# A change to a kernel

A Trainium2 kernel in raw Bass. Each change is traced through the code before it is run; then its result is given, and at the end why.

## The inputs

From the reference program:

~~~python
D_MODEL = 1024
BATCH = 1
SEQ = 256
DEPTH = 2
GRID_W = 64
CTX_LEN = 256
HEAD_DIM = 64
ROPE_BASE = 10000.0
NORM_EPS = 1e-6
GN_EPS = 1e-5
NEG_INF = -1e30
NA_HEADS = D_MODEL // HEAD_DIM // 2
NA_ROWS = 8
NA_COLS = 16
RET_HEADS = D_MODEL // HEAD_DIM // 2
RET_CHUNK = 128
W_A = NA_HEADS * HEAD_DIM
W_B = RET_HEADS * HEAD_DIM
AB_SPLITS = (W_A, 2 * W_A, 3 * W_A, 3 * W_A + W_B, 3 * W_A + 2 * W_B, 3 * W_A + 3 * W_B)
AB_IN = 3 * W_A + 4 * W_B
AB_OUT = W_A + W_B
SWA_Q_HEADS = D_MODEL // HEAD_DIM
SWA_KV_HEADS = 4
SWA_WINDOW = 128
SWA_Q_W = SWA_Q_HEADS * HEAD_DIM
SWA_KV_W = SWA_KV_HEADS * HEAD_DIM
SWA_IN = SWA_Q_W + 2 * SWA_KV_W
SWA_OUT = SWA_Q_W
PEER_HEADS = 8
PEER_KEYS = 128
PEER_EXPERTS = PEER_KEYS * PEER_KEYS
PEER_TOPK = 16
PEER_QDIM = 256
PEER_BLOCK = 128
kernel_name = 'hybrid_na_retention_swa_peer'
_drawn_inputs = setup_inputs
def setup_inputs(seed: int = 0) -> dict:
    key = jax.random.key(seed)
    ks = jax.random.split(key, 24)
    f32 = jnp.float32
    n_even = (DEPTH + 1) // 2
    n_odd = DEPTH // 2
    nrm = lambda k, shape, s: jax.random.normal(k, shape, f32) * s
    base_decay = jnp.log(-jnp.log1p(-jnp.power(2.0, -5.0 - jnp.arange(RET_HEADS, dtype=f32))))
    return {
        'x': nrm(ks[0], (BATCH, SEQ, D_MODEL), 1.0),
        'c': nrm(ks[1], (BATCH, D_MODEL), 1.0),
        'ctx': nrm(ks[2], (BATCH, CTX_LEN, D_MODEL), 1.0),
        'c_ctx': nrm(ks[3], (D_MODEL,), 1.0),
        'mod_w': nrm(ks[4], (DEPTH, D_MODEL, 6 * D_MODEL), D_MODEL ** -0.5),
        'mod_b': nrm(ks[5], (DEPTH, 6 * D_MODEL), 0.02),
        'norm1_g': 1.0 + nrm(ks[6], (DEPTH, D_MODEL), 0.02),
        'norm2_g': 1.0 + nrm(ks[7], (DEPTH, D_MODEL), 0.02),
        'ab_w_in': nrm(ks[8], (n_even, D_MODEL, AB_IN), D_MODEL ** -0.5),
        'ab_w_out': nrm(ks[9], (n_even, AB_OUT, D_MODEL), AB_OUT ** -0.5),
        'na_q_norm': 1.0 + nrm(ks[10], (n_even, HEAD_DIM), 0.02),
        'na_k_norm': 1.0 + nrm(ks[11], (n_even, HEAD_DIM), 0.02),
        'na_rpb': nrm(ks[12], (n_even, NA_HEADS, 2 * NA_ROWS - 1, 2 * NA_COLS - 1), 0.1),
        'ret_log_decay': base_decay[None, None, :] + nrm(ks[13], (n_even, 2, RET_HEADS), 0.05),
        'swa_w_in': nrm(ks[14], (n_odd, D_MODEL, SWA_IN), D_MODEL ** -0.5),
        'swa_w_out': nrm(ks[15], (n_odd, SWA_OUT, D_MODEL), SWA_OUT ** -0.5),
        'swa_q_norm': 1.0 + nrm(ks[16], (n_odd, HEAD_DIM), 0.02),
        'swa_k_norm': 1.0 + nrm(ks[17], (n_odd, HEAD_DIM), 0.02),
        'swa_sink': nrm(ks[18], (n_odd, SWA_Q_HEADS), 0.5),
        'peer_w_q': nrm(ks[19], (DEPTH, D_MODEL, PEER_HEADS * PEER_QDIM), D_MODEL ** -0.5),
        'peer_sub_keys': nrm(ks[20], (DEPTH, PEER_HEADS, 2, PEER_KEYS, PEER_QDIM // 2), (PEER_QDIM // 2) ** -0.5),
        'peer_u': nrm(ks[21], (DEPTH, PEER_EXPERTS, D_MODEL), D_MODEL ** -0.5),
        'peer_v': nrm(ks[22], (DEPTH, PEER_EXPERTS, D_MODEL), 0.5),
    }
def setup_inputs(seed=0):
    import zlib
    import numpy as np
    out = dict(_drawn_inputs(seed))
    spreads = {}
    factors = {'na_q_norm': 5.492,
     'na_k_norm': 4.765,
     'na_rpb': 3.386,
     'swa_q_norm': 8.0,
     'swa_k_norm': 8.0,
     'swa_sink': 8.0}
    for name, (base, spread) in spreads.items():
        noise = np.random.default_rng([zlib.crc32(name.encode()), seed]).standard_normal(out[name].shape)
        drawn = base * np.exp(spread * noise) if base else spread * noise
        out[name] = __import__('jax').numpy.asarray(drawn.astype(out[name].dtype))
    for name, factor in factors.items():
        out[name] = (out[name] * factor).astype(out[name].dtype)
    return out
~~~

## The kernel

This version passes the check below. Parts that the changes do not touch are left out, as marked.

~~~python
from contextlib import ExitStack
import numpy as np
import concourse.bass as bass
from concourse import mybir
ALU = mybir.AluOpType
ACT = mybir.ActivationFunctionType
AX = mybir.AxisListType.X
F32 = mybir.dt.float32
U32 = mybir.dt.uint32
P = 128
D = 1024
KC = D // P
TOK = 256
NT = 2 * TOK // P
HD = 64
# ... lines 16 to 18 left out
NEG = -1e30
LOWEST = -3.4e38
HEADS0 = 8
HEADS1, KV1 = 16, 4
BLK = 512
NW = 3
PH = 8
TOPK = 16
NU = 6
NV = 6
# ... lines 29 to 34 stand in the diff
T_IOTA = T_DIST + 2 * TOK
T_PERM = T_IOTA + TOPK
T_SUM4 = T_PERM + P
T_MASK = T_SUM4 + 2
T_END = T_MASK + 7 * P
def constant_table():
# ... lines 41 to 46 left out
    rope = np.concatenate([np.cos(ang), -np.sin(ang), np.sin(ang)], axis=1)
    t[:, T_ROPE:T_DIST] = rope.reshape(2, P, 96).transpose(1, 0, 2).reshape(P, 192)
# ... lines 49 to 56 stand in the diff
    t[8 * (n // 32) + 32 * (n // 8 % 4) + n % 8, T_PERM + n] = 1.0
    return t
# ... lines 59 to 71 left out
    total, at, out = sum(costs), 0.0, []
# ... lines 73 to 76 left out
def backbone(nc, a, out):
    with ExitStack() as ctx:
        def sb(name, shape, dt=F32):
            return ctx.enter_context(nc.sbuf_tensor(name, shape, dt))
        def sem(name):
            return ctx.enter_context(nc.semaphore(name))
        PASS = [(0, [2, 3]), (0, [0, 1]), (1, [0]), (1, [1])]
        NORM = [(0, [2, 3]), (0, [0, 1]), (1, [2, 3]), (1, [0]), (1, [1])]
        KIND0 = ["q", "k", "v", "rq", "rk", "rv", "gate"]
        UNITS, U_OF = [], []
        for l, tl in NORM:
            a0 = len(UNITS)
            if l == 0:
# ... lines 90 to 106 stand in the diff
        RET = [0, HEADS0, 3 * HEADS0]
        RMS = {k: n for n, k in enumerate([("n1", 0), ("n2", 0), ("n1", 1), ("n2", 1), ("n1", 2), ("n1", 3),
                                           ("n1", 4), ("n2", 2), ("n2", 3)])}
        ROW = {k: n for n, k in enumerate([(p, w) for p in range(4) for w in ("g1", "g2", "A2", "sh2")
                                           if (p, w) != (3, "g2")])}
        VEC = {"g1": 2, "sh2": 3, "A2": 4, "g2": 5}
        X = sb("resid", [P, NT, D])
        W = sb("wring", [P, NW, 2048])
        G2 = sb("g2_rows", [P, 2, D])
        TB = sb("table", [P, T_MASK])
        VC = sb("vec_cols", [P, P])
        MC = [sb(f"mod_cols{l}", [P, 48, 2]) for l in range(2)]
        SC = sb("silu_c", [P, KC, 32])
        gains = sb("gains", [P, 4, HD])
        LG = sb("log_gamma", [P, 4, 16])
# ... lines 122 to 127 stand in the diff
        TOPI = sb("top_idx", [P, 3, 16, TOPK], U32)
        IDX = sb("idx", [P, NR, TOPK], U32)
        BEST = sb("best", [P, NR, TOPK])
        EXPS = sb("exps", [P, NR, TOPK])
        EZ = sb("exp_sum", [P, 3, NR])
# ... lines 133 to 141 left out
        H2 = sb("h2", [P, 3, D])
        AR = sb("arena", [P, 18432])
        PS = ctx.enter_context(nc.psum_tensor("ps", [P, 8, 512], F32))
        ident = TB[:, T_ID:T_ID + P]
        perm = TB[:, T_PERM:T_SUM4]
        def view(a0, n, pattern, **k):
            return AR[:, a0:a0 + n].rearrange(pattern, **k)
        QA = view(0, 2048, "p (w c n) -> p w c n", w=2, c=4)
        KA = view(2048, 4096, "p (w c n) -> p w c n", w=2, c=4)
        VA = view(6144, 4096, "p (w t n) -> p w t n", w=2, t=NT)
        SK = view(0, 2048, "p (h n) -> p h n", h=16)
        K1T = view(2048, 2048, "p (c n) -> p c n", c=4)
        V1 = view(4096, 1024, "p (t n) -> p t n", t=NT)
        MASK = AR[:, 5120:5120 + 7 * P]
        Q1T = view(6144, 2048, "p (t c n) -> p t c n", t=2, c=8)
        O = view(10240, 2048, "p (t n) -> p t n", t=2)
        XN = O
        HT = view(12288, 2048, "p (k n) -> p k n", k=KC)
        M0 = 14336
# ... lines 161 to 163 left out
        PB = view(M0, 1024, "p (b n) -> p b n", b=2)
        PT = view(M0 + 1024, 1024, "p (b k n) -> p b k n", b=2, k=4)
        NB = view(M0 + 2048, 2048, "p (b t n) -> p b t n", b=2, t=2)
        ST = view(M0, 2048, "p (b w n) -> p b w n", b=2, w=2)
# ... lines 168 to 176 stand in the diff
            return PS[:, 6 if l == 0 and b >= 4 else b % 2, :]
        def MT(l):
            return PS[:, 7 if l == 0 else 5, :]
        QTB = view(M0, 512, "p (b n) -> p b n", b=2)
        ld_tab, ld_x, ld_row, ld_g = sem("ld_tab"), sem("ld_x"), sem("ld_row"), sem("ld_g")
        setup_t, setup_sc, sc_zero, dv = sem("setup_t"), sem("setup_sc"), sem("sc_zero"), sem("dve_chain")
        ld_mask = sem("ld_mask")
# ... lines 184 to 186 left out
        row_mm, row_ev = sem("row_mm"), sem("row_ev")
        n_ms, n_rt, n_rs = sem("n_ms"), sem("n_rt"), sem("n_rs")
        n1_xn, n1_tr, n1_ev = sem("n1_xn"), sem("n1_tr"), sem("n1_ev")
        pr_half, pr_mm, pr_free, pr_sq, pr_ms = sem("pr_half"), sem("pr_mm"), sem("pr_free"), sem("pr_sq"), sem("pr_ms")
# ... lines 191 to 196 stand in the diff
        op_tr, op_ev, op_half, op_mm, op_x = sem("op_tr"), sem("op_ev"), sem("op_half"), sem("op_mm"), sem("op_x")
        sk_in, n2_h, n2_tr, n2_ev = sem("sk_in"), sem("n2_h"), sem("n2_tr"), sem("n2_ev")
        pq_mm, pq_ev, ps_mm, tp_done = sem("pq_mm"), sem("pq_ev"), sem("ps_mm"), sem("tp_done")
# ... lines 200 to 204 left out
        v_used, tile_added, st_out = sem("v_used"), sem("tile_added"), sem("st_out")
        blocks = []
        def group(kind, l, n, b, split, freed):
            for half in range(2):
                blocks.append(((kind, n, b, half), kind, l, b, split, half, freed[half]))
        for n in range(4):
            group("mod", 0, 0, n, "K", [(mod_mm, 2 * n + 1), (mod_mm, 2 * n + 2)])
        def in_groups(j):
# ... lines 213 to 219 stand in the diff
                group("out", PASS[p][0], p, b, "K", [(op_half, o0 + nt * (b + 1)), (op_mm, o0 + nt * (b + 1))])
# ... lines 221 to 228 left out
        for n in range(12):
            group("mod", 1, 1, n, "K", [(mod_mm, 24 + 2 * n + 1), (mod_mm, 24 + 2 * n + 2)])
# ... lines 231 to 236 stand in the diff
            n = place[key]
            eng.wait_ge(w_in[n % NW], 16 * (n // NW + 1))
            return W[:, n % NW, :]
        def c_norm(j):
            return [2.0] + [0.5 * len(NORM[j][1])] * 4
# ... lines 242 to 249 stand in the diff
        def c_out(p):
            nt = len(PASS[p][1])
            return [1.8] + [0.5] * (2 * nt) + [6.8] * (2 * nt)
        def c_prep(p):
            nt = len(PASS[p][1])
            return [1.8] * 3 + [2.5] + [0.5] * (4 * nt) + [1.95 * nt] * 16 + [0.5]
        def table_of(*parts):
            out = {}
            for costs, first, last in parts:
                for s in spread(costs, first, last):
                    out[s] = out.get(s, 0) + 1
# ... lines 261 to 272 stand in the diff
                yield from s
# ... lines 274 to 283 left out
        def steps_at(T0, slot, steps):
            for _ in range(BESIDE[T0].get(slot, 0)):
                next(steps)
# ... lines 287 to 344 left out
        def _(pe):
            def turn(dst, src, n=P):
                return nc.tensor.transpose(dst, src, ident[0:n, 0:n])
            def ada(l, blocks_of_ada):
                for b in blocks_of_ada:
                    if l == 0 and b >= 5:
                        pe.wait_ge(mod_row, b)
                    for half in range(2):
                        w = w_wait(pe, ("mod", l, b, half)).rearrange("p (k n) -> p k n", n=512)
                        for q in range(4):
                            mm = nc.tensor.matmul(MP(l, b)[32 * q:32 * q + 32, :], SC[:, 4 * half + q, :], w[:, q, :],
                                                  start=half == 0, stop=half == 1, skip_group_check=True)
                        mm.then_inc(mod_mm, 1)
                        if half == 0 and b > blocks_of_ada[0]:
                            mod_turn(l, b - 1)
                        yield
                mod_turn(l, blocks_of_ada[-1])
                yield
# ... lines 363 to 371 left out
            def row(p, which):
                l, tl = PASS[p]
                c, v, n = tl[0] // 2, VEC[which], ROW[p, which]
                pe.wait_ge(mc_done, l + 2)
                if n:
                    pe.wait_ge(row_ev, n)
                for k in range(KC):
                    mm = nc.tensor.matmul(PS[:, 4 + k // 4, (k % 4) * P:(k % 4 + 1) * P],
                                          MC[l][:, v * KC + k, c:c + 1].broadcast_to([P, P]), ident, start=True, stop=True)
                mm.then_inc(row_mm, 1)
            def norm1(j):
                yield
                tl = NORM[j][1]
                nt = len(tl)
# ... lines 386 to 391 stand in the diff
                        pe.wait_ge(n1_ev, u - 1)
                    for kk in range(2):
                        for e in range(nt):
                            mm = turn(PS[:, 2 + m % 2, (kk * nt + e) * P:(kk * nt + e + 1) * P],
                                      XN[:, tl[e] % 2, (2 * m + kk) * P:(2 * m + kk + 1) * P])
                    mm.then_inc(n1_tr, 1)
# ... lines 398 to 407 stand in the diff
                        if u >= 3:
                            pe.wait_ge(pr_free, u - 2)
# ... lines 410 to 416 left out
                    if m >= u0 and UNITS[m][3] in TURNED:
                        n = turned[m]
                        pe.wait_ge(pr_qn, n + 1)
                        if n >= 2:
                            pe.wait_ge(pr_ev, n - 1)
                        for c in range(4):
# ... lines 423 to 471 stand in the diff
                        for c, kt in enumerate(kts):
                            val = VA[:, 0, kt, h * HD:(h + 1) * HD] if l == 0 else V1[:, kt, (h // 4) * HD:(h // 4 + 1) * HD]
# ... lines 474 to 479 stand in the diff
                pe.wait_ge(at_o, I_OF[p][1])
                pe.wait_ge(at_exp, I_OF[p][1])
# ... lines 482 to 506 left out
            def outp(p):
                l, tl = PASS[p]
# ... lines 509 to 516 stand in the diff
                    if n >= 2:
# ... lines 518 to 523 left out
                for u in range(2 * nt):
# ... lines 525 to 527 left out
                    for half in range(2):
# ... lines 529 to 532 left out
                        mm.then_inc((op_half, op_mm)[half], 1)
                    yield
            def prep(p):
# ... lines 536 to 542 stand in the diff
                pe.wait_ge(op_x, 2 * (t0 + nt))
# ... lines 544 to 603 left out
            turn(PS[:, 7, 0:16], W[0:16, 2, P:2 * P], 16).then_inc(setup_t, 1)
            pe.wait_ge(setup_sc, 1)
            for _ in chain(ada(0, range(4)), norm1(0), proj(0), beside(chain(attn(0), ret(0)), ada(0, range(4, 12))), outp(0)):
# ... lines 607 to 617 stand in the diff
                act.dma_start(NB[:, h % 2, :, 0:TOK], a["nab"][h].rearrange("(t p) n -> p t n", p=P)).then_inc(nb_in[h % 2], 16)
            def root(which, n, tl):
                act.wait_ge(n_ms, RMS[which, n] + 1)
                lo, hi = tl[0], tl[-1] + 1
                nc.scalar.activation(st[:, 2, lo:hi], st[:, 1, lo:hi], ACT.Sqrt).then_inc(n_rt, 1)
            def ada(l, bs):
                for b in bs:
                    yield
                    act.wait_ge(mod_mm, 24 * l + 2 * b + 2)
                    if b >= 2:
                        act.wait_ge(mod_tr, 12 * l + b - 1)
                    nc.scalar.activation(MR(l, b), MP(l, b), ACT.Copy).then_inc(mod_row, 1)
                    yield
                yield
            def norm1(j):
                l, tl = NORM[j]
                root("n1", j, tl)
                act.wait_ge(n_rs, RMS["n1", j] + 1)
                for t in tl:
                    nc.scalar.activation(XN[:, t % 2, :], X[:, t, :], ACT.Copy, scale=st[:, 3, t:t + 1]).then_inc(n1_xn, 1)
                yield
                for m in range(4):
# ... lines 640 to 645 stand in the diff
                        wd = 256 if UNITS[u][3] == "kv" else 512
                        act.wait_ge(pr_mm, u + 1)
# ... lines 648 to 658 left out
                    if m >= u0 and UNITS[m][3] in TURNED:
# ... lines 660 to 663 left out
                        if l == 0:
# ... lines 665 to 700 stand in the diff
                act.wait_ge(lg_done, 1)
# ... lines 702 to 722 left out
            def outp(p):
                l, tl = PASS[p]
                nt, t0 = len(tl), T_OF[p]
                yield
                for n in range(2 * nt):
                    t, q = tl[n // 2], n % 2
                    act.wait_ge(op_tr, 2 * t0 + n + 1)
                    if n == 0 and p < 3:
                        act.dma_start(SK, a["subk"][l]).then_inc(sk_in, 16)
                    nc.scalar.activation(HT[:, 4 * q:4 * q + 4, (t % 2) * P:(t % 2 + 1) * P],
                                         PS[:, 2 + n % 2, :].rearrange("p (c n) -> p c n", c=4), ACT.Copy).then_inc(op_ev, 1)
                    yield
                for u in range(2 * nt):
                    yield
# ... lines 737 to 777 left out
            def gathers(T0, T1_, steps):
                exps(8 * T0)
                exps(8 * T0 + 1)
                for slot in range(S1 * T0, S1 * T1_ + LAG):
                    if slot % TOPK == 0 and S1 * T0 < slot <= S1 * T1_:
# ... lines 783 to 789 stand in the diff
                    if slot % TOPK == 4 and 8 * T0 + 2 <= g < 8 * T1_:
                        exps(g)
                assert next(steps, "end") == "end"
# ... lines 793 to 802 left out
            nc.scalar.activation(LG[:, 0, :], LG[:, 3, :], ACT.Exp).then_inc(lg_e, 1)
            act.wait_ge(ld_x, 32)
            for _ in chain(ada(0, range(4)), norm1(0), proj(0), beside(chain(attn(0), ret(0)), ada(0, range(4, 12))), outp(0)):
# ... lines 806 to 816 stand in the diff
            def link(ins):
                count[0] += 1
                ins.then_inc(dv, 1)
                v.wait_ge(dv, count[0])
# ... lines 821 to 830 left out
            def row(dst, p, which):
                n = ROW[p, which]
                v.wait_ge(row_mm, n + 1)
                nc.vector.tensor_copy(dst, PS[:, 4:6, :].rearrange("p b n -> p (b n)")).then_inc(row_ev, 1)
# ... lines 835 to 846 left out
            def ada(l, bs):
                for _ in range(2 * len(bs)):
                    yield
                mod_cols(l, bs[0], bs[-1] + 1)
                yield
# ... lines 852 to 881 left out
            def heads(x):
                return x.rearrange("p (h d) -> p h d", d=HD)
# ... lines 884 to 894 left out
            def part_b(u):
# ... lines 896 to 941 left out
                for e in range(2):
                    if t < 2:
                        ins = nc.vector.tensor_tensor(q4[:, :, e, :], heads(T1[:, 0:256]), heads(T2[:, 0:256]), ALU.add)
                    else:
                        ins = nc.vector.tensor_copy(q4[:, :, e, :], heads(base))
# ... lines 947 to 967 stand in the diff
                            ins = nc.vector.tensor_reduce(neg_max, PS[:, i % 2, 0:nk], AX, ALU.max, negate=True)
                        else:
                            if i - 2 >= i0:
                                v.wait_ge(at_tr, i - 1)
                            if l == 0:
# ... lines 973 to 985 stand in the diff
                        nc.vector.tensor_copy(PT[:, m % 2, 0:nk // P, :], PS[:, 2 + m % 2, 0:nk].rearrange("p (k n) -> p k n", n=P))\
                          .then_inc(at_pT, 1)
                    if i - 2 >= i0:
# ... lines 989 to 1000 stand in the diff
                if n >= 1:
# ... lines 1002 to 1005 left out
            def ret(p):
# ... lines 1007 to 1039 left out
                for t in range(2):
                    oc = heads(OC[:, t, :])
                    link(nc.vector.tensor_tensor(oc, oc, gst[:, 3, t, :].unsqueeze(2).broadcast_to([P, 8, HD]), ALU.mult))
                    nc.vector.tensor_tensor(O[:, t, 512:1024], OC[:, t, :], O[:, t, 512:1024], ALU.mult).then_inc(rt_o, 1)
                v.wait_ge(rt_o, 2 * p + 2)
                yield
# ... lines 1046 to 1053 stand in the diff
                v.wait_ge(row_ev, ROW[p, "g1"] + 1)
                for u in range(2 * nt):
# ... lines 1056 to 1076 stand in the diff
                    v.wait_ge(u_dot, S1 * (t0 + nt - 3))
                rms("n2", p, tl, lambda t: H2[:, (t0 + tl.index(t)) % 3, :])
# ... lines 1079 to 1086 stand in the diff
                    yield
                for hp in range(17):
# ... lines 1089 to 1161 left out
            def add_tile(T):
# ... lines 1163 to 1170 left out
                ins.then_inc(tile_added, 1)
                v.wait_ge(tile_added, T + 1)
            def gathers(T0, T1_, steps):
# ... lines 1174 to 1180 stand in the diff
                        add_tile(slot // S1 - 1)
                    if slot >= S1 * T1_:
# ... lines 1183 to 1207 left out
            mod_cols(0, 0, 4)
            for _ in chain(n0, proj(0), beside(chain(attn(0), ret(0)), ada(0, range(4, 12))), outp(0)):
# ... lines 1210 to 1220 stand in the diff
def kernel(**inputs):
# ... lines 1222 to 1244 left out
~~~

## The check

Each version is built for the chip and then run in the instruction-level simulator with its race detector on. The run must end, and the outputs must be finite and agree with the reference within bounds. A version can fail by a data race, a semaphore race, a deadlock, NaN or inf, wrong values, a read of memory that it has not written, or a refusal by the build. The simulator fills memory that was never written with NaN and refuses most reads of bytes that still belong to an earlier tile. The race detector takes semaphore waits and drains, with what follows from them, as order. Queue order serves between TensorE's matmuls and transposes, except in the row-tile case below; on another engine it does not order a compute instruction's write after an earlier compute instruction's read, whatever the distance. It also counts as data races, when nothing orders them, two engines on one PSUM bank and 32-partition quadrant, reads included; two matmuls from different row tiles of one tiling mode into one bank and quadrant; and two Pool instructions in which different Q7 cores both read or both write the same 16 partitions, the cores being counted from each operand's start partition. A wait on an engine's compute instruction covers its earlier compute instructions. Most reads of SBUF or PSUM bytes last written under another tensor's name are refused, padding included.

## Change 1, to the kernel above

~~~diff
--- before.py
+++ after.py
@@ -29,6 +29,7 @@
 NR = 4
 PAIR = 2 * TOPK
 LAG = PAIR + 4
+ACT_AFTER, DVE_AFTER = 1, 2
 T_ID = 0
 T_ROPE = T_ID + P
 T_DIST = T_ROPE + 2 * 96
@@ -49,8 +50,8 @@
     i, j = np.arange(TOK)[None, :], np.arange(TOK)[:, None]
     t[:, T_DIST:T_DIST + 2 * TOK] = (i - j).reshape(2, P, TOK).transpose(1, 0, 2).reshape(P, 2 * TOK)
     out = np.abs(i - j) > WINDOW
-    t[:, T_MASK:T_MASK + P] = np.where(out, NEG, 0.0)[P:, :P]
-    t[:, T_MASK + 4 * P:T_MASK + 5 * P] = np.where(out, NEG, 0.0)[:P, P:]
+    t[:, T_MASK + 2 * P:T_MASK + 3 * P] = np.where(out, NEG, 0.0)[P:, :P]
+    t[:, T_MASK + 6 * P:T_END] = np.where(out, NEG, 0.0)[:P, P:]
     t[:, T_IOTA:T_PERM] = np.arange(TOPK)
     t[:, T_SUM4:T_MASK] = np.arange(P)[:, None] % 32 == np.arange(2)
     n = np.arange(P)
@@ -90,17 +91,23 @@
                 UNITS += [(0, g, t, k) for g, k in enumerate(KIND0) for t in tl]
             else:
                 UNITS += [(1, 2, t, "kv") for t in tl]
-                if tl[0] < 2:
-                    UNITS += [(1, g, t, "q") for g in range(2) for t in tl]
+                if tl[0] == 0:
+                    UNITS += [(1, g, 0, "q") for g in range(2)]
             U_OF.append((a0, len(UNITS)))
+        UNITS += [(1, g, 1, "q") for g in range(2)]
+        U_OF.append((U_OF[-1][1], len(UNITS)))
         NORMED, TURNED = ("q", "k", "kv"), ("q", "k", "kv", "rq", "rk")
         normed = [sum(u[3] in NORMED for u in UNITS[:n]) for n in range(len(UNITS) + 1)]
         turned = [sum(u[3] in TURNED for u in UNITS[:n]) for n in range(len(UNITS) + 1)]
         ITEMS, I_OF = [], []
-        for l, tl in PASS:
+        for l, heads_of, tl in ((0, HEADS0, [2, 3]), (0, HEADS0, [0, 1]), (1, HEADS1, [0]), (1, KV1, [0]), (1, HEADS1, [1])):
             a0 = len(ITEMS)
-            ITEMS += [(l, h, t) for h in range((HEADS0, HEADS1)[l]) for t in tl]
+            ITEMS += [(l, h, t) for h in range(heads_of) for t in tl]
             I_OF.append((a0, len(ITEMS)))
+        EARLY, LATE = 2, 3
+        LAST_I = [I_OF[n][1] for n in (0, 1, LATE, 4)]
+        J_OF = [0, 1, 3, 4, 5]
+        KEYS1 = [2, 3, 0, 1]
         XN_OF = np.cumsum([0] + [len(tl) for _, tl in NORM]).tolist()
         T_OF = np.cumsum([0] + [len(tl) for _, tl in PASS]).tolist()
         TILE = [(l, t) for l, tl in PASS for t in tl]
@@ -122,6 +129,7 @@
         sink = sb("sink", [P, 2, HEADS1])
         st = sb("stats", [P, 4, NT])
         sums = sb("sums", [P, 3, 16])
+        late = sb("late_sums", [P, 4, 16])
         gst = sb("gn_stats", [P, 4, 2, 8])
         nst = sb("unit_stats", [P, 2, 3, 8])
         TOPV = sb("top_vals", [P, 3, 16, TOPK])
@@ -168,9 +176,10 @@
         DC = view(M0 + 2048, 1024, "p (w n) -> p w n", w=2)
         DT = view(M0 + 3072, 1024, "p (w n) -> p w n", w=2)
         OC = view(M0, 1024, "p (t n) -> p t n", t=2)
-        G1 = AR[:, M0:M0 + 1024]
+        G1 = [AR[:, M0:M0 + 1024] if p != 2 else AR[:, 8192:9216] for p in range(4)]
         YT = view(M0 + 1024, 1024, "p (b n) -> p b n", b=2)
-        ROWS2 = view(M0 + 2048, 2048, "p (w n) -> p w n", w=2)
+        A2 = [AR[:, M0 + 2048:M0 + 3072] if p != 2 else AR[:, 9216:10240] for p in range(4)]
+        SH2 = AR[:, M0 + 3072:M0 + 4096]
         def MR(l, b):
             return VB[:, b % 2, 0:512] if l == 0 else AR[:, M0 + 2048 + 512 * (b % 2):M0 + 2560 + 512 * (b % 2)]
         def MP(l, b):
@@ -191,6 +200,7 @@
         pr_rt, pr_qn, pr_tr, pr_ev, pr_gate = sem("pr_rt"), sem("pr_qn"), sem("pr_tr"), sem("pr_ev"), sem("pr_gate")
         at_s, at_max, at_exp, at_tr = sem("at_s"), sem("at_max"), sem("at_exp"), sem("at_tr")
         at_pT, at_pv, at_o = sem("at_pT"), sem("at_pv"), sem("at_o")
+        at_d, at_a = sem("at_d"), sem("at_a")
         nb_in = [sem(f"nb_in{i}") for i in range(2)]
         rt_arg, rt_exp, rt_dc, rt_s = sem("rt_arg"), sem("rt_exp"), sem("rt_dc"), sem("rt_s")
         rt_m, rt_pv, rt_var, rt_sd, rt_o = sem("rt_m"), sem("rt_pv"), sem("rt_var"), sem("rt_sd"), sem("rt_o")
@@ -213,7 +223,7 @@
             u0, u1 = U_OF[j]
             for g in dict.fromkeys(UNITS[u][1] for u in range(u0, u1)):
                 last = max(u for u in range(u0, u1) if UNITS[u][1] == g)
-                group("in", NORM[j][0], j, g, "K", [(pr_half, last + 1), (pr_mm, last + 1)])
+                group("in", UNITS[u0][0], j, g, "K", [(pr_half, last + 1), (pr_mm, last + 1)])
         def out_groups(p):
             nt, o0 = len(PASS[p][1]), 2 * T_OF[p]
             for b in range(2):
@@ -231,6 +241,7 @@
         for j in (2, 3, 4):
             in_groups(j)
         out_groups(2)
+        in_groups(5)
         out_groups(3)
         place = {b[0]: n for n, b in enumerate(blocks)}
         def w_wait(eng, key):
@@ -242,8 +253,8 @@
         def c_proj(j):
             u0, u1 = U_OF[j]
             return [7.2] * (u1 - u0) + [0.5] * 2
-        def c_attn(p):
-            i0, i1 = I_OF[p]
+        def c_attn(n):
+            i0, i1 = I_OF[n]
             return [2.9] * (i1 - i0) + [1.0] * 2
         def c_ret(p):
             return [4.0] * (HEADS0 + 1) + [2.0]
@@ -261,12 +272,13 @@
             return out
         S1 = TOPK * 8
         c1 = c_norm(1) + c_proj(1) + c_attn(1) + c_ret(1) + c_out(1) + c_prep(1)
-        c3 = c_attn(3) + c_out(3) + c_prep(3)
+        c2 = c_norm(3) + c_proj(3) + c_attn(EARLY) + [1.0] * 4
+        c3 = c_proj(5) + c_attn(4) + c_out(3) + c_prep(3)
         WINDOWS = [(0, 4), (4, 6)]
         READY = [3 + 1 + 4 * len(tl) + 5 for _, tl in PASS]
         BESIDE = {0: table_of((c_prep(0)[READY[0]:], 1, 19), (c1, 19, 14 * TOPK + 8),
                               ([3.4] * 24 + [1.0], 2 * S1, 3 * S1), (c_norm(2) + c_proj(2), 3 * S1, 3 * S1 + 24),
-                              (c_norm(3) + c_proj(3), 3 * S1 + LAG + 4, 4 * S1 - 10)),
+                              (c2, 3 * S1 + LAG + 4, 4 * S1 + LAG - 8)),
                   4: table_of((c_prep(2)[READY[2]:], 4 * S1 + 1, 4 * S1 + 13), (c3, 4 * S1 + 13, 4 * S1 + 6 * TOPK + 8))}
         def chain(*steps):
             for s in steps:
@@ -386,6 +398,8 @@
                 pe.wait_ge(n1_xn, XN_OF[j + 1])
                 pe.wait_ge(*[(mc_done, 1), (tp_done, 16), (tp_done, 32), (pr_ev, turned[U_OF[2][1]]),
                              (pr_ev, turned[U_OF[3][1]])][j])
+                if j == 4:
+                    pe.wait_ge(at_pT, I_OF[EARLY][1])
                 for m in range(4):
                     u = 4 * j + m
                     if m >= 2:
@@ -398,10 +412,16 @@
                     yield
             def proj(j):
                 u0, u1 = U_OF[j]
-                pe.wait_ge(n1_ev, 4 * j + 4)
+                pe.wait_ge(n1_ev, 4 * min(j, 4) + 4)
                 if j:
-                    pe.wait_ge(pq_ev, 16 * min(j, 2))
-                    pe.wait_ge(row_ev, ROW[min(j, 2) - 1, "sh2"] + 1)
+                    done = (0, 1, 2, 2, 2, 3)[j]
+                    pe.wait_ge(pq_ev, 16 * done)
+                    pe.wait_ge(tp_done, 16 * done)
+                    pe.wait_ge(row_ev, ROW[done - 1, "sh2"] + 1)
+                if j == 4:
+                    pe.wait_ge(at_max, I_OF[EARLY][1])
+                    pe.wait_ge(at_o, I_OF[EARLY][1])
+                    pe.wait_ge(row_ev, ROW[2, "sh2"] + 1)
                 for u in range(u0, u1 + 2):
                     if u < u1:
                         l, g, t, kind = UNITS[u]
@@ -423,49 +443,39 @@
                             mm = turn(PS[:, 2 + n % 2, c * P:(c + 1) * P], QN[:, n % 2, c * P:(c + 1) * P])
                         mm.then_inc(pr_tr, 1)
                     yield
-            def keep_busy(p):
-                if p == 2:
-                    nc.tensor.matmul(PS[:, 6, 0:TOK], ident, TB[:, T_DIST:T_DIST + TOK], start=True, stop=True)
-            def attn(p):
-                i0, i1 = I_OF[p]
-                j = [0, 1, 4, 4][p]
+            def keep_busy():
+                nc.tensor.matmul(PS[:, 6, 0:TOK], ident, TB[:, T_DIST:T_DIST + TOK], start=True, stop=True)
+            def attn(n):
+                i0, i1 = I_OF[n]
+                j = J_OF[n]
                 pe.wait_ge(pr_ev, turned[U_OF[j][1]])
                 pe.wait_ge(pr_free, U_OF[j][1])
-                if p == 2:
-                    pe.wait_ge(tile_added, 4)
-                    pe.wait_ge(ld_mask, 16)
-                if p == 3:
-                    pe.wait_ge(tp_done, 48)
-                    pe.wait_ge(pq_ev, 48)
-                    pe.wait_ge(row_ev, ROW[2, "sh2"] + 1)
                 for i in range(i0, i1 + 2):
                     if i < i1:
                         l, h, t = ITEMS[i]
                         lo = HD * (h % 2)
                         if l == 0:
                             q, k = QA[lo:lo + HD, 0, h // 2, (t % 2) * P:(t % 2 + 1) * P], KA[lo:lo + HD, 0, h // 2, :]
+                            k = k[:, TOK:] if t >= 2 else k
                         else:
                             q, k = Q1T[lo:lo + HD, t, h // 2, :], K1T[lo:lo + HD, h // 4, :]
+                            k = k[:, 0:3 * P] if n == EARLY else k
                         if i >= 2:
                             pe.wait_ge(at_max if ITEMS[i - 2][2] < 2 else at_exp, i - 1)
-                        if t >= 2:
-                            mm = nc.tensor.matmul(PS[:, i % 2, 0:TOK], q, k[:, TOK:], start=True, stop=True)
-                        else:
-                            mm = nc.tensor.matmul(PS[:, i % 2, :], q, k, start=True, stop=True)
-                        mm.then_inc(at_s, 1)
-                    keep_busy(p)
+                        nk = {0: TOK, EARLY: 3 * P}.get(n, 2 * TOK)
+                        nc.tensor.matmul(PS[:, i % 2, 0:nk], q, k, start=True, stop=True).then_inc(at_s, 1)
                     if i0 <= i - 1 < i1:
                         m = i - 1
                         pe.wait_ge(at_exp, m + 1)
                         if m >= 2:
                             pe.wait_ge(at_pT, m - 1)
-                        for c in range(4 if ITEMS[m][2] < 2 else 2):
+                        for c in range({0: 2, EARLY: 3}.get(n, 4)):
                             mm = turn(PS[:, 2 + m % 2, c * P:(c + 1) * P], PB[:, m % 2, c * P:(c + 1) * P])
                         mm.then_inc(at_tr, 1)
                     if i - 2 >= i0:
                         m = i - 2
                         l, h, t = ITEMS[m]
-                        kts = [0, 1, 2, 3] if t < 2 else [2, 3]
+                        kts = {0: [2, 3], 1: [0, 1, 2, 3], EARLY: KEYS1[0:3], 4: KEYS1}[n]
                         pe.wait_ge(at_pT, m + 1)
                         if m >= 2:
                             pe.wait_ge(at_o, m - 1)
@@ -474,6 +484,45 @@
                             mm = nc.tensor.matmul(PS[:, 4 + m % 2, 0:HD], PT[:, m % 2, c, :], val,
                                                   start=c == 0, stop=c == len(kts) - 1)
                         mm.then_inc(at_pv, 1)
+                    yield
+            def attn_late():
+                i0, i1 = I_OF[LATE]
+                pe.wait_ge(pr_ev, turned[U_OF[4][1]])
+                pe.wait_ge(pr_free, U_OF[4][1])
+                pe.wait_ge(tile_added, 4)
+                for i in range(i0, i1 + 2):
+                    if i < i1:
+                        if i - 2 >= i0:
+                            pe.wait_ge(at_max, i - 1)
+                        for e in range(4):
+                            h = 4 * (i - i0) + e
+                            lo = HD * (h % 2)
+                            mm = nc.tensor.matmul(PS[:, i % 2, e * P:(e + 1) * P], Q1T[lo:lo + HD, 0, h // 2, :],
+                                                  K1T[lo:lo + HD, h // 4, 3 * P:4 * P], start=True, stop=True)
+                        mm.then_inc(at_s, 1)
+                    keep_busy()
+                    if i0 <= i - 1 < i1:
+                        m = i - 1
+                        pe.wait_ge(at_exp, m + 1)
+                        if m - 2 >= i0:
+                            pe.wait_ge(at_pT, m - 1)
+                        for e in range(4):
+                            mm = turn(PS[:, 2 + m % 2, e * P:(e + 1) * P], PB[:, m % 2, e * P:(e + 1) * P])
+                        mm.then_inc(at_tr, 1)
+                    if i - 2 >= i0:
+                        m = i - 2
+                        g = m - i0
+                        pe.wait_ge(at_pT, m + 1)
+                        for e in range(4):
+                            c = (g % 2) * 4 + e
+                            mm = nc.tensor.matmul(PS[:, 4 + g // 2, c * HD:(c + 1) * HD], PT[:, m % 2, e, :],
+                                                  V1[:, 1, g * HD:(g + 1) * HD], start=True, stop=True)
+                        mm.then_inc(at_pv, 1)
+                    yield
+            def rows2():
+                pe.wait_ge(at_o, I_OF[EARLY][1])
+                for which in ("g1", "g2", "A2", "sh2"):
+                    row(2, which)
                     yield
             def ret(p):
                 per = p + 1
@@ -509,8 +558,9 @@
                 nt, t0 = len(tl), T_OF[p]
                 if l == 0:
                     pe.wait_ge(rt_o, 2 * p + 2)
-                pe.wait_ge(at_o, I_OF[p][1])
-                row(p, "g1")
+                pe.wait_ge(at_o, LAST_I[p])
+                if p != 2:
+                    row(p, "g1")
                 yield
                 for n in range(2 * nt):
                     t, q = tl[n // 2], n % 2
@@ -536,7 +586,7 @@
                 l, tl = PASS[p]
                 nt, t0 = len(tl), T_OF[p]
                 for which in ("g2", "A2", "sh2"):
-                    if (p, which) in ROW:
+                    if p != 2 and (p, which) in ROW:
                         row(p, which)
                     yield
                 yield
@@ -607,11 +657,11 @@
                 pass
             rest = ready(0, prep(0))
             gathers(0, 4, chain(rest, norm1(1), proj(1), attn(1), ret(1), outp(1), prep(1),
-                                ada(1, range(12)), norm1(2), proj(2), norm1(3), proj(3)))
-            for _ in chain(norm1(4), proj(4), attn(2), outp(2)):
+                                ada(1, range(12)), norm1(2), proj(2), norm1(3), proj(3), attn(EARLY), rows2()))
+            for _ in chain(norm1(4), proj(4), attn_late(), outp(2)):
                 pass
             rest = ready(2, prep(2))
-            gathers(4, 6, chain(rest, attn(3), outp(3), prep(3)))
+            gathers(4, 6, chain(rest, proj(5), attn(4), outp(3), prep(3)))
         @block.scalar
         def _(act):
             def load_bias(h):
@@ -640,6 +690,10 @@
                     yield
             def proj(j):
                 u0, u1 = U_OF[j]
+                if j == 4:
+                    act.wait_ge(at_tr, I_OF[EARLY][1])
+                if j == 5:
+                    act.wait_ge(ps_mm, 48)
                 for u in range(u0, u1 + 2):
                     if u < u1 and UNITS[u][3] in NORMED:
                         n = normed[u]
@@ -665,36 +719,55 @@
                             dst = (QA[:, int(kind == "rq"), :, e * P:(e + 1) * P] if kind in ("q", "rq")
                                    else KA[:, int(kind == "rk"), :, t * P:(t + 1) * P])
                         else:
-                            dst = Q1T[:, t, 4 * g:4 * g + 4, :] if kind == "q" else K1T[:, :, t * P:(t + 1) * P]
+                            dst = Q1T[:, t, 4 * g:4 * g + 4, :] if kind == "q" else K1T[:, :, (t + 2) % 4 * P:((t + 2) % 4 + 1) * P]
                         nc.scalar.activation(dst, PS[:, 2 + n % 2, :].rearrange("p (c n) -> p c n", c=4), ACT.Copy,
                                              scale=HD ** -0.5 if kind in ("q", "rq") else 1.0).then_inc(pr_ev, 1)
                     yield
-            def attn(p):
-                i0, i1 = I_OF[p]
-                l = PASS[p][0]
-                j = [0, 1, 4, 4][p]
+            def attn(n):
+                i0, i1 = I_OF[n]
+                l = ITEMS[i0][0]
+                j = J_OF[n]
                 act.wait_ge(pr_free, U_OF[j][1])
                 act.wait_ge(pr_ms, normed[U_OF[j][1]])
                 if l == 0:
                     nc.scalar.activation(O[:, :, 512:1024], O[:, :, 512:1024], ACT.Silu).then_inc(pr_gate, 1)
-                if p == 1:
+                if n == 1:
                     act.wait_ge(pr_qn, turned[U_OF[j][1]])
                     load_bias(0)
                     load_bias(1)
                 for i in range(i0, i1 + 2):
                     if i < i1:
                         _, h, t = ITEMS[i]
-                        nk = TOK if t >= 2 else 2 * TOK
+                        nk = {0: TOK, EARLY: 3 * P}.get(n, 2 * TOK)
                         act.wait_ge(at_max, i + 1)
                         if t >= 2 and i - 2 >= i0:
                             act.wait_ge(at_tr, i - 1)
-                        if p == 1 and t == 0 and 1 <= h < HEADS0 - 1:
+                        if n == 1 and t == 0 and 1 <= h < HEADS0 - 1:
                             load_bias(h + 1)
                         if l == 1:
                             nc.scalar.activation(sums[:, 2, i % 16:i % 16 + 1], sink[:, 0, h:h + 1], ACT.Exp, bias=sums[:, 1, i % 16:i % 16 + 1])
-                        nc.scalar.activation(PB[:, i % 2, 0:nk], PS[:, i % 2, 0:nk] if t >= 2 else PB[:, i % 2, :], ACT.Exp,
+                        nc.scalar.activation(PB[:, i % 2, 0:nk], PS[:, i % 2, 0:nk] if t >= 2 else PB[:, i % 2, 0:nk], ACT.Exp,
                                              scale=1.0 if t >= 2 else -1.0, bias=sums[:, 1, i % 16:i % 16 + 1],
                                              accum_out=sums[:, 0, i % 16:i % 16 + 1]).then_inc(at_exp, 1)
+                    yield
+            def attn_late():
+                i0, i1 = I_OF[LATE]
+                for i in range(i0, i1 + 2):
+                    if i < i1:
+                        act.wait_ge(at_max, i + 1)
+                        for e in range(4):
+                            h = 4 * (i - i0) + e
+                            ins = nc.scalar.activation(PB[:, i % 2, e * P:(e + 1) * P], PB[:, i % 2, e * P:(e + 1) * P], ACT.Exp,
+                                                       scale=-1.0, bias=late[:, 0, h:h + 1], accum_out=late[:, 1, h:h + 1])
+                        ins.then_inc(at_exp, 1)
+                        g = i - i0
+                        if g % 2:
+                            act.wait_ge(at_d, g // 2 + 1)
+                            a = late[:, 2, 8 * (g // 2):8 * (g // 2) + 8]
+                            nc.scalar.activation(a, a, ACT.Exp).then_inc(at_a, 1)
+                    yield
+            def rows2():
+                for _ in range(4):
                     yield
             def ret(p):
                 dist = TB[:, T_DIST:T_DIST + 2 * TOK]
@@ -783,7 +856,7 @@
                         g = slot // TOPK - 1
                         act.wait_ge(u_dot, slot)
                         nc.scalar.activation(av_[:, 1, g % 2, :], av_[:, 0, g % 2, :], ACT.Gelu).then_inc(act_done, 1)
-                    steps_at(T0, slot, steps)
+                    steps_at(T0, slot - ACT_AFTER, steps)
                     if slot % PAIR == 2 and S1 * T0 + PAIR < slot < S1 * T1_ + PAIR:
                         spread_out(slot // PAIR - 1)
                     g = slot // TOPK + 1
@@ -806,11 +879,11 @@
                 pass
             rest = ready(0, prep(0))
             gathers(0, 4, chain(rest, norm1(1), proj(1), attn(1), ret(1), outp(1), prep(1),
-                                ada(1, range(12)), norm1(2), proj(2), norm1(3), proj(3)))
-            for _ in chain(norm1(4), proj(4), attn(2), outp(2)):
+                                ada(1, range(12)), norm1(2), proj(2), norm1(3), proj(3), attn(EARLY), rows2()))
+            for _ in chain(norm1(4), proj(4), attn_late(), outp(2)):
                 pass
             rest = ready(2, prep(2))
-            gathers(4, 6, chain(rest, attn(3), outp(3), prep(3)))
+            gathers(4, 6, chain(rest, proj(5), attn(4), outp(3), prep(3)))
         @block.vector
         def _(v):
             count = [0]
@@ -947,21 +1020,25 @@
                 ins.then_inc(pr_qn, 1)
             def proj(j):
                 u0, u1 = U_OF[j]
+                if j == 4:
+                    v.wait_ge(at_pv, I_OF[EARLY][1])
                 for u in range(u0, u1 + 2):
                     if u < u1 and UNITS[u][3] in NORMED:
                         part_a(u)
                     if u0 <= u - 1 < u1:
                         part_b(u - 1)
                     yield
-            def attn(p):
-                i0, i1 = I_OF[p]
-                l = PASS[p][0]
-                if p == 1:
+            def attn(n):
+                i0, i1 = I_OF[n]
+                l = ITEMS[i0][0]
+                if n == 1:
                     link(nc.vector.memset(NB[:, :, :, TOK:2 * TOK], 0.0))
+                if n == EARLY:
+                    v.wait_ge(ld_mask, 16)
+                nk = {0: TOK, EARLY: 3 * P}.get(n, 2 * TOK)
                 for i in range(i0, i1 + 2):
                     if i < i1:
                         _, h, t = ITEMS[i]
-                        nk = TOK if t >= 2 else 2 * TOK
                         v.wait_ge(at_s, i + 1)
                         neg_max = sums[:, 1, i % 16:i % 16 + 1]
                         if t >= 2:
@@ -973,13 +1050,12 @@
                                 v.wait_ge(nb_in[h % 2], 16 * (h // 2 + 1))
                                 bias, least = NB[:, h % 2, t, :], 3.4e38
                             else:
-                                bias, least = MASK[:, 3 * P * (1 - t):3 * P * (1 - t) + 4 * P], sink[:, 1, h:h + 1]
-                            ins = nc.vector.tensor_tensor_reduce(PB[:, i % 2, :], PS[:, i % 2, :], bias, -1.0, least,
+                                bias, least = MASK[:, 3 * P:6 * P] if n == EARLY else MASK[:, 0:4 * P], sink[:, 1, h:h + 1]
+                            ins = nc.vector.tensor_tensor_reduce(PB[:, i % 2, 0:nk], PS[:, i % 2, 0:nk], bias, -1.0, least,
                                                                  ALU.add, ALU.min, neg_max)
                         ins.then_inc(at_max, 1)
                     if i0 <= i - 1 < i1:
                         m = i - 1
-                        nk = TOK if ITEMS[m][2] >= 2 else 2 * TOK
                         v.wait_ge(at_tr, m + 1)
                         if m >= 2:
                             v.wait_ge(at_pv, m - 1)
@@ -989,12 +1065,67 @@
                         m = i - 2
                         _, h, t = ITEMS[m]
                         v.wait_ge(at_pv, m + 1)
-                        if l == 1:
-                            link(nc.vector.tensor_tensor(sums[:, 0, m % 16:m % 16 + 1], sums[:, 0, m % 16:m % 16 + 1], sums[:, 2, m % 16:m % 16 + 1], ALU.add))
-                        link(nc.vector.reciprocal(sums[:, 2, m % 16:m % 16 + 1], sums[:, 0, m % 16:m % 16 + 1]))
-                        nc.vector.tensor_scalar(O[:, t % 2, h * HD:(h + 1) * HD], PS[:, 4 + m % 2, 0:HD], sums[:, 2, m % 16:m % 16 + 1],
-                                                None, ALU.mult).then_inc(at_o, 1)
-                    yield
+                        total = sums[:, 0, m % 16:m % 16 + 1]
+                        into = O[:, t % 2, h * HD:(h + 1) * HD]
+                        if n == EARLY:
+                            nc.vector.tensor_tensor(total, total, sums[:, 2, m % 16:m % 16 + 1], ALU.add)
+                            nc.vector.tensor_copy(into, PS[:, 4 + m % 2, 0:HD]).then_inc(at_o, 1)
+                        else:
+                            if l == 1:
+                                link(nc.vector.tensor_tensor(total, total, sums[:, 2, m % 16:m % 16 + 1], ALU.add))
+                            link(nc.vector.reciprocal(sums[:, 2, m % 16:m % 16 + 1], total))
+                            nc.vector.tensor_scalar(into, PS[:, 4 + m % 2, 0:HD], sums[:, 2, m % 16:m % 16 + 1],
+                                                    None, ALU.mult).then_inc(at_o, 1)
+                    yield
+            def attn_late():
+                i0, i1 = I_OF[LATE]
+                for i in range(i0, i1 + 2):
+                    if i < i1:
+                        g = i - i0
+                        v.wait_ge(at_s, i + 1)
+                        if i - 2 >= i0:
+                            v.wait_ge(at_tr, i - 1)
+                        for e in range(4):
+                            h = 4 * g + e
+                            ins = nc.vector.tensor_tensor_reduce(PB[:, i % 2, e * P:(e + 1) * P], PS[:, i % 2, e * P:(e + 1) * P],
+                                                                 MASK[:, 6 * P:7 * P], -1.0, sums[:, 1, h:h + 1],
+                                                                 ALU.add, ALU.min, late[:, 0, h:h + 1])
+                        ins.then_inc(at_max, 1)
+                        if g % 2:
+                            w = slice(8 * (g // 2), 8 * (g // 2) + 8)
+                            v.wait_ge(at_max, i + 1)
+                            nc.vector.tensor_tensor(late[:, 2, w], late[:, 0, w], sums[:, 1, w], ALU.subtract).then_inc(at_d, 1)
+                    if i0 <= i - 1 < i1:
+                        m = i - 1
+                        v.wait_ge(at_tr, m + 1)
+                        if m - 2 >= i0:
+                            v.wait_ge(at_pv, m - 1)
+                        nc.vector.tensor_copy(PT[:, m % 2, :, :], PS[:, 2 + m % 2, :].rearrange("p (k n) -> p k n", n=P))\
+                          .then_inc(at_pT, 1)
+                    if i - 2 >= i0 and (i - 2 - i0) % 2:
+                        e = (i - 2 - i0) // 2
+                        w = slice(8 * e, 8 * e + 8)
+                        old = late[:, 2, w].unsqueeze(2).broadcast_to([P, 8, HD])
+                        o = heads(O[:, 0, 512 * e:512 * e + 512])
+                        v.wait_ge(at_a, e + 1)
+                        nc.vector.tensor_tensor(o, o, old, ALU.mult)
+                        link(nc.vector.tensor_tensor(late[:, 3, w], sums[:, 0, w], late[:, 2, w], ALU.mult))
+                        link(nc.vector.tensor_tensor(late[:, 3, w], late[:, 3, w], late[:, 1, w], ALU.add))
+                        v.wait_ge(at_pv, i - 1)
+                        nc.vector.reciprocal(late[:, 3, w], late[:, 3, w])
+                        link(nc.vector.tensor_tensor(o, o, heads(PS[:, 4 + e, :]), ALU.add))
+                        nc.vector.tensor_tensor(o, o, late[:, 3, w].unsqueeze(2).broadcast_to([P, 8, HD]), ALU.mult).then_inc(at_o, 2)
+                    yield
+            def rows2():
+                row(G1[2], 2, "g1")
+                yield
+                v.wait_ge(tile_added, 2)
+                row(G2[:, 0, :], 2, "g2")
+                yield
+                row(A2[2], 2, "A2")
+                yield
+                row(SH2, 2, "sh2")
+                yield
             def decay_arg(p, h):
                 dist = TB[:, T_DIST:T_DIST + 2 * TOK]
                 n = HEADS0 * p + h
@@ -1046,8 +1177,9 @@
             def outp(p):
                 l, tl = PASS[p]
                 nt, t0 = len(tl), T_OF[p]
-                v.wait_ge(at_tr, I_OF[p][1])
-                row(G1, p, "g1")
+                v.wait_ge(at_tr, LAST_I[p])
+                if p != 2:
+                    row(G1[p], p, "g1")
                 yield
                 for n in range(2 * nt):
                     yield
@@ -1056,21 +1188,21 @@
                     b, t = u // nt, tl[u % nt]
                     v.wait_ge(op_mm, 2 * t0 + u + 1)
                     xs = X[:, t, b * BLK:(b + 1) * BLK]
-                    link(nc.vector.tensor_tensor(YT[:, u % 2, :], PS[:, u % 2, :], G1[:, b * BLK:(b + 1) * BLK], ALU.mult))
+                    link(nc.vector.tensor_tensor(YT[:, u % 2, :], PS[:, u % 2, :], G1[p][:, b * BLK:(b + 1) * BLK], ALU.mult))
                     nc.vector.tensor_tensor(xs, xs, YT[:, u % 2, :], ALU.add).then_inc(op_x, 1)
                     v.wait_ge(op_x, 2 * t0 + u + 1)
                     yield
             def prep(p):
                 l, tl = PASS[p]
                 nt, t0 = len(tl), T_OF[p]
-                if (p, "g2") in ROW:
-                    if p == 2:
-                        v.wait_ge(tile_added, 2)
-                    row(G2[:, (0, 1, 0)[p], :], p, "g2")
-                yield
-                row(ROWS2[:, 0, :], p, "A2")
-                yield
-                row(ROWS2[:, 1, :], p, "sh2")
+                if p < 2:
+                    row(G2[:, p, :], p, "g2")
+                yield
+                if p != 2:
+                    row(A2[p], p, "A2")
+                yield
+                if p != 2:
+                    row(SH2, p, "sh2")
                 yield
                 v.wait_ge(row_ev, ROW[p, "sh2"] + 1)
                 if t0 + nt > 3:
@@ -1079,8 +1211,8 @@
                 for e, t in enumerate(tl):
                     h2 = H2[:, (t0 + e) % 3, :]
                     link(nc.vector.scalar_tensor_tensor(out=h2, in0=X[:, t, :], scalar=st[:, 3, t:t + 1],
-                                                        in1=ROWS2[:, 0, :], op0=ALU.mult, op1=ALU.mult))
-                    nc.vector.tensor_tensor(h2, h2, ROWS2[:, 1, :], ALU.add).then_inc(n2_h, 1)
+                                                        in1=A2[p], op0=ALU.mult, op1=ALU.mult))
+                    nc.vector.tensor_tensor(h2, h2, SH2, ALU.add).then_inc(n2_h, 1)
                 v.wait_ge(n2_h, t0 + nt)
                 yield
                 for n in range(4 * nt):
@@ -1174,7 +1306,7 @@
                 route(8 * T0)
                 route(8 * T0 + 1)
                 for slot in range(S1 * T0, S1 * T1_ + LAG):
-                    steps_at(T0, slot, steps)
+                    steps_at(T0, slot - DVE_AFTER, steps)
                     if slot % TOPK == 1 and S1 * T0 + TOPK < slot <= S1 * T1_ + 1:
                         weigh(slot // TOPK - 1)
                     if slot % S1 == LAG and slot - S1 >= S1 * T0 and slot < S1 * T1_:
@@ -1210,11 +1342,11 @@
                 pass
             rest = ready(0, prep(0))
             gathers(0, 4, chain(rest, norm1(1), proj(1), attn(1), ret(1), outp(1), prep(1),
-                                ada(1, range(12)), norm1(2), proj(2), norm1(3), proj(3)))
-            for _ in chain(norm1(4), proj(4), attn(2), outp(2)):
+                                ada(1, range(12)), norm1(2), proj(2), norm1(3), proj(3), attn(EARLY), rows2()))
+            for _ in chain(norm1(4), proj(4), attn_late(), outp(2)):
                 pass
             rest = ready(2, prep(2))
-            gathers(4, 6, chain(rest, attn(3), outp(3), prep(3)))
+            gathers(4, 6, chain(rest, proj(5), attn(4), outp(3), prep(3)))
 _INS = ["x", "c", "ctx", "c_ctx", "mod_w", "mod_b", "norm1_g", "norm2_g", "ab_w_in", "ab_w_out", "na_q_norm",
         "na_k_norm", "ret_log_decay", "swa_w_in", "swa_w_out", "swa_q_norm", "swa_k_norm", "swa_sink",
         "peer_w_q"]
~~~

### Trace

1. Hunks in order.
- Constants: `ACT_AFTER, DVE_AFTER = 1, 2`. The mask table moves to blocks 2 and 6.
- `UNITS`/`U_OF` gain a sixth entry, the two q units of tile 1. `ITEMS`/`I_OF` have five ranges. `LAST_I`, `J_OF` and `KEYS1` are new.
- `late` [P,4,16] is added. `G1[2]` and `A2[2]` go to arena 8192..10240, `SH2` to M0+3072. Semaphores `at_d` and `at_a` are new.
- Weights: `in_groups(5)`. Costs: c2, c3.
- PE: waits in norm1(4) and proj; attn(n); new attn_late on banks 0..5; rows2 on banks 4,5; outp and prep skip rows of pass 2.
- ACT: proj waits, K1T key order, attn, attn_late, steps one slot later.
- DVE: the same parts, steps two slots later; final driver chains.

2. Ranges by hand. I_OF = (0,16), (16,32), (32,48), (48,52), (52,68). LAST_I = [16, 32, 52, 68]. EARLY covers 16 heads of tile 0 against three key blocks. LATE has four items, each holding four heads against the last block. For EARLY `i % 16` equals h, so `sums[:, 1, h]` really is head h's value when attn_late reads it.

3. Does the mask match the key order? K1T places tile t at `(t + 2) % 4`, so the order is 2,3,0,1, as in `KEYS1`. The table puts query 1/key 0 at block 2 and query 0/key 1 at block 6. EARLY reads blocks 3..5, all zero; attn(4) reads 0..3, with the mask at position 2, where tile 0 sits; LATE reads block 6. The three uses are consistent.

4. Does the late arithmetic merge correctly? `late[:,0]` is min(old negative max, new values). `late[:,2]` is new minus old, that is old max minus new max, and its Exp is the rescale factor. The total is `sums0*alpha + late1`, with the sink already in sums0. O is `(O*alpha + PV)/total`. The maths is sound.

5. Are the late DVE steps ordered? EARLY's unlinked add into `total` and copy into O precede `v.wait_ge(at_max, i + 1)`, and a wait covers earlier work. `o*old` is followed by link calls before o is read again. The reciprocal is covered by the link after `o + PS`. `old` is read after `at_a`. `at_o` rises by 2 twice, 48 to 52, which meets `LAST_I[2]`.

6. Semaphore values. DVE `at_pv >= i - 1` at i=51 asks for 50, reached by PE at items 48 and 49. ACT's `at_d` of 1 follows item 49's maximum and 2 follows item 51's. PE's at_max, at_exp and at_pT each rise once per item. No cycle shows here.

7. Which banks does attn_late use on PE? At i=48 the scores go to bank 0, at 49 to bank 1. The inner loop is

`for e in range(4): h = 4 * (i - i0) + e; lo = HD * (h % 2)`
`nc.tensor.matmul(PS[:, i % 2, e * P:(e + 1) * P], Q1T[lo:lo + HD, 0, h // 2, :], K1T[lo:lo + HD, h // 4, 3 * P:4 * P], start=True, stop=True)`.

At i=48, e=0: h=0, lo=0, operands on partitions 0..63, output bank 0 columns 0..127. At e=1: h=1, lo=64, operands on partitions 64..127, output bank 0 columns 128..255. e=2 returns to lo=0 and e=3 to lo=64. All outputs cover 128 partitions, so all four quadrants of bank 0.

8. Are two such matmuls in different row tiles? The Trainium skill's tensor engine page takes the row position from where lhsT and rhs start in SBUF. With K=64 these are rows 0 and 64 of one tiling mode, and matmuls in distinct row groups run concurrently. Disjoint columns do not separate them: the PSUM page reports that two TensorE writes from different row tiles into one bank × quadrant raise the collision error, or give silently wrong sums.

9. Does anything order e=0 before e=1? The only wait is `pe.wait_ge(at_max, i - 1)` ahead of the e loop, and only from i=50. Between the four matmuls nothing stands, and the increment is on the last alone. Queue order does not serve across row tiles of one tiling mode that write one bank and quadrant. The pair is unordered on every schedule.

10. Did the former form have this? In attn(n), one head goes to each bank, `PS[:, i % 2, ...]`. In EARLY and attn(4) h and the bank both alternate with i: bank 0 always takes lo=0 and bank 1 lo=64. Reuse of a bank also waits on `at_max` or `at_exp` of i-2. That closes attn(n); the fusion of four heads into one bank is what opens the gap.

11. Of the other late PE work, transposes take PB over 128 partitions, and PV matmuls contract 128 partitions, so they are not row-tiled. PV at g=0,1 goes to bank 4, g=2,3 to bank 5. Prior readers of 4,5 are covered by proj(4)'s waits on `at_o` 48 and `row_ev` 12. Banks 2,3 are covered by `at_pT` 48 and `pr_ev`.

12. Rows kept early: `G1[2]` and `A2[2]` lie in the former VA space, above Q1T's end at 8192. `G2[:, 0]` is overwritten after `tile_added` 2. The tiles of pass 1 use `G2[:, 1]`, so that holds. SH2 at M0+3072 must survive proj(4); the scratch views at lines 161 to 163 are left out, so this stays unsettled.

13. proj(5): PE waits `pq_ev`, `tp_done` 48 and the sh2 row; ACT waits `ps_mm` 48. Tile 1's HT half is untouched by outp(2), which writes `(t % 2) * P` with t=0. The order of `in_groups(5)` between out groups 2 and 3 matches the drivers. c2's lengths match too: 5+5+18+4 steps. Its last slot, shifted by 2, stays below 4*S1+LAG.

14. Ranking. The certain fault is the pair e=0/e=1 at i=48 in bank 0, repeated for all four items. Nothing found earlier in execution fails for certain, and no operand looks illegal to the build. The forecast is a data race reported on PSUM when attn_late's first scores are issued.

Verdict before the run: it fails with a data race (chance of passing: 6 in 100).

### Result

The version failed with a data race.

~~~text
PsumBankConflict: PSUM bank conflict (core 0): PE WRITE(ps) and the earlier PE WRITE(ps) both use PSUM bank 0, partitions 0-31, and nothing orders them: the earlier instruction is PE instruction #2771 and engine PE is only synchronized with PE instructions through #2770. PSUM collision: two Tensor Engine matmuls from different row tiles (stationary operands at SBUF partitions 0 and 64, tiling mode 64x128) write the same PSUM bank quadrant (partitions 0-127 and 0-127) without ordering. The PE array runs different row tiles of one tiling mode concurrently; on trn2 this is NRT error 1004 (PSUM_COLLISION) at 4 or more fp32 columns per matmul and silently wrong sums at 1-2 columns.
Prior Instruction I-10219 :  PE Matmult wait:S[tile_added]>=4 out=[dt.float32@ps_set:[[4096, 128], [1, 128]]] in=[dt.float32@arena_set+2432:[[18432, 64], [1, 128]], dt.float32@arena_set+6144:[[18432, 64], [1, 128]]] start_tensor_calc=True stop_tensor_calc=True tile_size=(64, 128) tile_position=(0, 0) 
Current Instruction I-10220 :  PE Matmult out=[dt.float32@ps_set+128:[[4096, 128], [1, 128]]] in=[dt.float32@arena_set+1182080:[[18432, 64], [1, 128]], dt.float32@arena_set+1185792:[[18432, 64], [1, 128]]] start_tensor_calc=True stop_tensor_calc=True tile_size=(64, 128) tile_position=(64, 0) 
~~~

## Trying a fix

Steps 7 to 9 found it: instructions I-10219 and I-10220 are e=0 and e=1 of item 48, stationary partitions 0 and 64, both in bank 0. Each bank needs one row tile, so its item must take heads of one parity; all printed per-head users must follow.

~~~diff
--- before.py
+++ after.py
@@ -496,5 +496,5 @@
                             pe.wait_ge(at_max, i - 1)
                         for e in range(4):
-                            h = 4 * (i - i0) + e
+                            h = 8 * ((i - i0) // 2) + 2 * e + (i - i0) % 2
                             lo = HD * (h % 2)
                             mm = nc.tensor.matmul(PS[:, i % 2, e * P:(e + 1) * P], Q1T[lo:lo + HD, 0, h // 2, :],
@@ -515,7 +515,8 @@
                         pe.wait_ge(at_pT, m + 1)
                         for e in range(4):
-                            c = (g % 2) * 4 + e
+                            c = 2 * e + g % 2
                             mm = nc.tensor.matmul(PS[:, 4 + g // 2, c * HD:(c + 1) * HD], PT[:, m % 2, e, :],
-                                                  V1[:, 1, g * HD:(g + 1) * HD], start=True, stop=True)
+                                                  V1[:, 1, (2 * (g // 2) + e // 2) * HD:(2 * (g // 2) + e // 2 + 1) * HD],
+                                                  start=True, stop=True)
                         mm.then_inc(at_pv, 1)
                     yield
@@ -757,5 +758,5 @@
                         act.wait_ge(at_max, i + 1)
                         for e in range(4):
-                            h = 4 * (i - i0) + e
+                            h = 8 * ((i - i0) // 2) + 2 * e + (i - i0) % 2
                             ins = nc.scalar.activation(PB[:, i % 2, e * P:(e + 1) * P], PB[:, i % 2, e * P:(e + 1) * P], ACT.Exp,
                                                        scale=-1.0, bias=late[:, 0, h:h + 1], accum_out=late[:, 1, h:h + 1])
@@ -1087,5 +1088,5 @@
                             v.wait_ge(at_tr, i - 1)
                         for e in range(4):
-                            h = 4 * g + e
+                            h = 8 * (g // 2) + 2 * e + g % 2
                             ins = nc.vector.tensor_tensor_reduce(PB[:, i % 2, e * P:(e + 1) * P], PS[:, i % 2, e * P:(e + 1) * P],
                                                                  MASK[:, 6 * P:7 * P], -1.0, sums[:, 1, h:h + 1],
~~~

Items 48 and 50 now use only partitions 0 to 63 in bank 0, items 49 and 51 only 64 to 127 in bank 1. Each pair still covers eight consecutive heads, so the odd-item arithmetic and all counts stay. The value columns and output places follow the heads. The remaining risk is a hidden fault after this point, chiefly whether the left-out scratch views spare SH2, and the shifted steps in the second gather window. Chance of passing: 77 in 100.

The patched version passed the check.

The patch cures the fault: inside each bank, the score matmuls now come from one row tile, with no added wait, and all four heads per item stay. The run, which was not on a chip, found the outputs within bounds with the new head order. The hunks were not tested apart. "Each bank needs one row tile" is too strong, since a wait between the differing matmuls would also order them.

## Why change 1 failed

The deciding rule is in the PSUM page of the Trainium skill and in the message: different row tiles of one tiling mode may not write one bank and quadrant at the same time. Before the change, each layer-1 item put one head's scores in a bank, and reuse two items later followed `at_max`.

A chip would be harmed too: the page measured error 1004 at 4 or more fp32 columns, and these matmuls write 128. This kernel was not run on one.

The trace in hindsight. The forecast was right, by the right cause: steps 7 to 9 name the exact pair. Step 10 correctly says what protected the single-head form.

Two statements are false. Step 1: "attn_late on banks 0..5"; `keep_busy()` also writes bank 6. Step 9: "The only wait is `pe.wait_ge(at_max, i - 1)` ahead of the e loop"; waits on `pr_ev`, `pr_free` and `tile_added` also precede it, though none orders head 0 before head 1.

Step 12 left SH2 open because scratch views are left out. The patched version keeps that placement and passed, so the check found no fault there.

To carry over. When a change packs several matmuls that contract fewer than 128 partitions into one PSUM bank, compare the start partitions of their operands. Matmuls from different row tiles of one tiling mode, such as starts at 0 and 64 with K=64, need separate banks, separate quadrants, or a wait or an explicit drain between them; disjoint columns are not enough.
